# A change to a kernel

A Trainium2 kernel in raw Bass. Each change is traced through the code before it is run; then its result is given, and at the end why.

## The inputs

From the reference program:

~~~python
D_MODEL = 1024
BATCH = 1
SEQ = 1024
DEPTH = 2
DEC_BATCH = 1
DEC_SEQ = 64
PAST_LEN = 128
CHUNK = 64
PLE_DIM = 256
ALPHA = (2 * DEPTH) ** 0.25
BETA = (8 * DEPTH) ** -0.25
NORM_EPS = 1e-5
A_WIDTH = D_MODEL // 2
A_BLOCKS = 8
A_BLOCK_DIM = A_WIDTH // A_BLOCKS
A_CONV = 4
A_C = 8.0
B_HEADS = 4
B_HEAD_DIM = 128
B_WIDTH = B_HEADS * B_HEAD_DIM
B_CONV = 4
C_HEAD_DIM = 64
C_WIDTH = D_MODEL // 2
C_HEADS = C_WIDTH // C_HEAD_DIM
C_DECAY_LORA = 64
C_AAA_LORA = 64
C_GATE_LORA = 128
C_LNX_EPS = 64e-5
C_PROJ = 3 * C_WIDTH + C_DECAY_LORA + C_AAA_LORA + C_GATE_LORA
D_HEADS = 4
D_Q_LORA = 384
D_KV_LORA = 256
D_NOPE = 128
D_ROPE = 64
D_V = 128
D_WIDTH = D_HEADS * D_V
D_PROJ = D_Q_LORA + D_KV_LORA + D_ROPE
MLA_SCALE = (D_NOPE + D_ROPE) ** -0.5
ROPE_THETA = 10000.0
Q_BLOCK = 128
D_FF = 2816
FFN_CONV = 3
IN0 = 2 * A_WIDTH + 4 * B_WIDTH + 2 * B_HEADS
IN1 = C_PROJ + D_PROJ
kernel_name = 'hybrid_streaming_encoder_step'
~~~

The reference program's inputs, by name, type and shape:

~~~text
x_prompt: float32 [1, 1024, 1024]
x_sample: float32 [1, 64, 1024]
state_a_conv: float32 [1, 3, 512]
state_a_h: float32 [1, 512]
state_b_conv: float32 [1, 3, 1536]
state_b_s: float32 [1, 4, 128, 128]
state_c_shift: float32 [1, 1, 1792]
state_c_s: float32 [1, 8, 64, 64]
cache_d_ckv: float32 [1, 128, 256]
cache_d_krope: float32 [1, 128, 64]
state_ffn_conv: float32 [2, 1, 2, 5632]
p_prompt: float32 [2, 1, 1024, 256]
p_sample: float32 [2, 1, 64, 256]
w_in0: float32 [1024, 3080]
a_conv_w: float32 [4, 512]
a_conv_b: float32 [512]
a_w_r: float32 [8, 64, 64]
a_b_r: float32 [512]
a_w_i: float32 [8, 64, 64]
a_b_i: float32 [512]
a_lambda: float32 [512]
b_conv_w: float32 [4, 1536]
b_a_log: float32 [4]
b_dt_bias: float32 [4]
b_norm_g: float32 [128]
w_out0: float32 [1024, 1024]
w_in1: float32 [1024, 2496]
c_mu: float32 [1792]
c_w0: float32 [512]
c_w2: float32 [64, 512]
c_a0: float32 [512]
c_a2: float32 [64, 512]
c_g2: float32 [128, 512]
c_k_k: float32 [512]
c_k_a: float32 [512]
c_r_k: float32 [8, 64]
c_lnx_g: float32 [512]
c_lnx_b: float32 [512]
d_qa_g: float32 [384]
d_w_qb: float32 [384, 768]
d_kva_g: float32 [256]
d_w_kvb: float32 [256, 1024]
w_out1: float32 [1024, 1024]
ln_mix_g: float32 [2, 1024]
ln_mix_b: float32 [2, 1024]
ffn_w_up: float32 [2, 1024, 5632]
ffn_conv_w: float32 [2, 3, 5632]
ffn_conv_b: float32 [2, 5632]
ffn_w_down: float32 [2, 2816, 1024]
ln_ffn_g: float32 [2, 1024]
ln_ffn_b: float32 [2, 1024]
ple_w_gate: float32 [2, 1024, 1024]
ple_b_gate: float32 [2, 1024]
ple_w_proj: float32 [2, 256, 1024]
~~~

## The kernel

This version passes the check below. Parts that the changes do not touch are left out, as marked.

~~~python
def _np():
    import numpy as np
    return np
def column_plan():
    names = [("a_conv_w0", 4), ("a_conv_w1", 4), ("a_conv_w2", 4), ("a_conv_w3", 4)]
    plan, at = {}, 0
    for name, n in [("conv0_w0", 16), ("conv0_w1", 16), ("conv0_w2", 16), ("conv0_w3", 16), ("conv0_b", 16),
                    ("a_b_r", 4), ("a_b_i", 4), ("a_lambda", 4), ("b_norm_g", 1), ("c_mu", 14), ("c_w0", 4), ("c_a0", 4),
                    ("c_k_k", 4), ("c_k_a", 4), ("c_r_k", 4), ("c_lnx_g", 4), ("c_lnx_b", 4), ("d_qa_g", 3), ("d_kva_g", 2)]:
        plan[name] = at
        at += n
    for layer in range(2):
# ... lines 13 to 18 left out
    plan, at = {}, 0
# ... lines 20 to 27 left out
    plan, at = {}, 0
# ... lines 29 to 32 left out
S0, P0, NT = 4, 72, 1096
def lay_out(inp):
# ... lines 35 to 74 left out
    w1 = a["w_in1"]
# ... lines 76 to 91 left out
    def col(v):
        return np.asarray(v).reshape(-1, 128).T
    cp, ncol = column_plan()
    columns = np.zeros((128, ncol), f32)
# ... lines 96 to 113 left out
    sp, nsmall = small_plan()
# ... lines 115 to 145 left out
    inv = (f32(10000.0) ** (-np.arange(32, dtype=f32) / f32(32))).astype(f32)
# ... lines 147 to 167 left out
def gather(r):
    np = _np()
    op, _ = out_plan()
    def rows(v, at, n):
        return np.ascontiguousarray(v[:, :, at:at + n].transpose(2, 1, 0).reshape(1, n, -1))
# ... lines 173 to 178 left out
    for at in (3, 0):
        out.append(rows(conv[:, 0:4], at, 3))
    for at in (1, 0):
        out.append(rows(h, at, 1)[0])
    for at in (3, 0):
# ... lines 184 to 186 left out
    for at in (1, 0):
# ... lines 188 to 193 left out
    for at in (2, 0):
        out.append(np.stack([rows(f[:, i * 44:(i + 1) * 44], at, 2) for i in range(2)]))
    return tuple(out)
def build(nc, io, NU):
# ... lines 198 to 203 left out
    NB, BW = 4, NT // 4
    TILE = NT * 4
    cp, NCOL = column_plan()
# ... lines 207 to 212 left out
    with ctx:
        def sb(name, shape, dt=F32):
            return ctx.enter_context(nc.sbuf_tensor(name, shape, dt))
        def sem(name):
            return ctx.enter_context(nc.semaphore(name))
# ... lines 218 to 220 left out
        COL = sb("COL", [128, NCOL])
        SMALL = sb("SMALL", [128, NSMALL])
        KEPT = sb("KEPT", [128, NKEPT])
        EPS = sb("EPS", [128, 4])
# ... lines 225 to 228 left out
        KOC = [sb("KOC%d" % p, [128, 4]) for p in range(2)]
        base = -(-nc.sbuf_base // 32) * 32
        SLAB = (nc.sbuf_usable_end - base) // 32 * 32
        PS = ctx.enter_context(nc.psum_tensor("PS", [128, 8, 512], F32))
        def at(name, shape, offset, dt=F32):
            assert offset % 32 == 0
            n = 4
            for x in shape[1:]:
                n *= x
            assert offset + n <= SLAB, (name, offset + n, SLAB)
            return nc.alloc_sbuf_tensor_at(name, shape, dt, offset=base + offset)
        XH = at("XH", [128, 8, NT], 0, F32R)
        XL = at("XL", [128, 8, NT], 8 * TILE, F32R)
        AR = 16 * TILE
# ... lines 243 to 293 left out
        place = [AR]
        def room(name, shape, dt=F32):
            t, n = at(name, shape, place[0], dt), 4
            for x in shape[1:]:
                n *= x
            place[0] += -(-n // 32) * 32
            return t
# ... lines 301 to 320 stand in the diff
        def col(name, j=0):
            return COL[:, cp[name] + j:cp[name] + j + 1]
        def col_at(name, j):
            return COL[:, ds(cp[name] + j, 1)]
        BETA = BETA36[:, :].rearrange("p (c h) -> p c h", h=4)
        PSBA = PS[:, 7, 0:72].rearrange("p (c j) -> p c j", j=8)
        def col4(name):
            return COL[:, cp[name]:cp[name] + 4]
# ... lines 329 to 334 stand in the diff
        hi_split, unit_split = sem("hi_split"), sem("unit_split")
        unit_done, part_done = sem("unit_done"), sem("part_done")
        slot_act, slot_dve = sem("slot_act"), sem("slot_dve")
# ... lines 338 to 368 left out
        swapped, kr_done, kr_out, qkv_read = sem("swapped"), sem("kr_done"), sem("kr_out"), sem("qkv_read")
        q_rotated, v_done, v_read = sem("q_rotated"), sem("v_done"), sem("v_read")
        a_scores, a_max, a_probs, a_turned, a_keys, a_keys2 = [sem("a_" + x) for x in (
# ... lines 372 to 377 stand in the diff
            "c_in", "c_pe", "c_act", "c_dve", "c_pool")]
        x_hi, x_lo, x_out, y_out = sem("x_hi"), sem("x_lo"), sem("x_out"), sem("y_out")
        OUT_UNIT, OUT_PART = (24, 108 + 26), (0, 72 + 5)
# ... lines 381 to 384 left out
        class Stages:
            def __init__(self, *names):
                self.index = {n: k + 1 for k, n in enumerate(names)}
                self.count = len(names)
            def at(self, i, name):
                return i * self.count + self.index[name] + 1
            def before(self, i):
                return i * self.count + 1
# ... lines 393 to 406 left out
        class Steps:
# ... lines 408 to 417 left out
            def leave(self, count):
                assert self.n - self.start == self.per, (self.n - self.start, self.per)
                self.n, self.i = self.start + self.per * count, None
        def banks(slot, width=BW):
            return PS[:, 4 * slot:4 * slot + 4, 0:width]
# ... lines 423 to 446 stand in the diff
            return isinstance(j[0], int) and j == C_SAMPLE
        def starts_set(j):
            return isinstance(j[0], int) and j == (0, 0)
# ... lines 450 to 453 left out
        def chunk_columns(j, p):
            if is_sample(j):
                return slice(S0, S0 + 64)
            first = P0 + 64 * p + 128 * j[1]
            return slice(first, first + 64) if isinstance(j[0], int) else ds(128 * j[0] + first, 64)
        def run_chunks(eng, do):
# ... lines 460 to 468 left out
            with eng.Fori(1, 8) as i:
                together(FIRST, (i, 0), 0, SECOND, (i, -1), 1)
                together(FIRST, (i, 0), 1, SECOND, (i, 0), 0)
            together(FIRST, C_SAMPLE, 0, SECOND, (0, 7), 1)
            for x in SECOND:
                do(x, C_SAMPLE, 0)
# ... lines 475 to 482 stand in the diff
            return slice(64 * h, 64 * h + 64)
        PAIR_ID, PAIR_ONES = small("pair_identity", 64), small("pair_ones", 128)
        def flat(x):
            return x[:, :, :].rearrange("p m n -> p (m n)")
# ... lines 487 to 501 left out
        def matmul_unit(slot, ring, first, nk, hi, lo, width=BW):
# ... lines 503 to 513 left out
        def _(sp):
            sp.dma_start(COL[:, :], io["columns"]).then_inc(params_in, 16)
            sp.dma_start(SMALL[:, :], io["small"]).then_inc(params_in, 16)
            for k in range(8):
                sp.dma_start(X32[:, k, :], io["x"][:, k, :]).then_inc(x_in, 16)
            for s in range(2):
                sp.dma_start(RAW[:, s, :], io["units"][s]).then_inc(raw_in[s], 16)
            def load_units(first, last):
                with sp.Fori(first, last) as i:
                    for s in range(2):
                        sp.wait_ge(unit_split, 2 * i + s - 1)
# ... lines 525 to 544 stand in the diff
            sp.wait_ge(outs_done, 16)
        @block.gpsimd
        def _(pool):
            ZERO = EPS[:, 3:4]
            def zeros(h):
                return EPS[half(h), 3:4].unsqueeze(2).to_broadcast([64, 4, 64])
# ... lines 551 to 561 left out
            split_units(0, OUT_UNIT[1] // 2 + 1)
            def c_step(name, j, p):
                if name != "prep1":
# ... lines 565 to 571 stand in the diff
                    last = nc.gpsimd.tensor_tensor(A_B[p][half(h), :, half(h)], ARI[p][half(h), :, 0:64], zeros(h), ALU.add)
                last.then_inc(c_pool[p], 1)
                pool.wait_ge(c_dve[p], C_DVE.at(j, "bs"))
                for h in range(2):
                    last = nc.gpsimd.tensor_tensor(B_B[p][half(h), :, half(h)], B_S[p][half(h), :, :], zeros(h), ALU.add)
                last.then_inc(c_pool[p], 1)
# ... lines 578 to 581 left out
        def _(pe):
            pe.sem_inc(unit_done, 2)
            pe.wait_ge(xl_ready, 8)
            with pe.Fori(0, 12) as i:
                for s in range(2):
                    pe.wait_ge(unit_split, 2 * i + s + 1)
                    pe.wait_ge(slot_act, 2 * i + s + 1)
                    matmul_unit(s, s, 0, 8, XH, XL).then_inc(unit_done, 1)
# ... lines 590 to 716 left out
            def layer_end(l):
                first = OUT_UNIT[l]
# ... lines 719 to 861 left out
            def c_blocks(out, lhs, rhs, more=()):
                terms = [(lhs, rhs)] + list(more)
                for m in range(4):
                    for n, (l, r) in enumerate(terms):
                        last = nc.tensor.matmul(out[:, m, :], l[:, m, :], r if len(r.shape) == 2 else r[:, m, :],
                                                start=n == 0, stop=n == len(terms) - 1)
                return last
# ... lines 869 to 897 stand in the diff
                    pe.wait_ge(c_dve[p], C_DVE.at(j, "rs"))
                    for m in range(4):
                        last = nc.tensor.matmul(k_group(p)[:, m // 2, 192 * (m % 2):192 * (m % 2) + 192], K_B[p][:, m, :],
                                                ARI[p][:, m, :], start=True, stop=True)
                    last.then_inc(s, 1)
                    pe.wait_ge(c_pool[p], C_POOL.at(j, "b"))
# ... lines 904 to 907 left out
                elif name == "prep3":
                    pe.wait_ge(c_act[p], C_ACT.at(j, "kt"))
                    pe.wait_ge(c_dve[p], C_DVE.at(j, "rk"))
                    c_blocks(stacked(p, 1, 0), LM_B[p], PAIR_ID).then_inc(s, 1)
                    c_blocks(stacked(p, 2, 0), V_B[p], PAIR_ID).then_inc(s, 1)
                elif name[0] == "w":
                    pe.wait_ge(c_dve[p], C_DVE.at(j, "lm%d" % level))
                    c_blocks(stacked(p, 1, 0), LM_B[p], TT_S[p]).then_inc(s, 1)
# ... lines 916 to 922 left out
                elif name == "carry1":
# ... lines 924 to 926 left out
                    elif not is_first(j, p):
                        pe.wait_ge(c_dve[1 - p], C_DVE.at(other(j, p), "m"))
                    pe.wait_ge(c_act[p], C_ACT.at(j, "vt"))
                    c_blocks(stacked(p, 1, 0), A_B[p], state, [(AK_B[p], V_S[p])]).then_inc(s, 1)
                elif name == "carry2":
                    pe.wait_ge(c_act[p], C_ACT.at(j, "x"))
                    pe.wait_ge(c_dve[p], C_DVE.at(j, "tt5"))
                    c_blocks(stacked(p, 2, 0), TT_B[p], X_S[p]).then_inc(s, 1)
                elif name == "carry3":
                    pe.wait_ge(c_act[p], C_ACT.at(j, "u"))
                    c_blocks(stacked(p, 3, 0), BT_B[p], U_S[p], [(KT_B[p], V_S[p])]).then_inc(s, 1)
                    if is_sample(j):
                        pe.wait_ge(c_state_set, 1)
                    elif not is_first(j, p):
                        pe.wait_ge(c_act[1 - p], C_ACT.at(other(j, p), "mb"))
# ... lines 942 to 956 stand in the diff
            step = Steps(act, act_step)
            def root(j):
                act.wait_ge(norm_sum, j + 1)
# ... lines 960 to 967 left out
            for k in range(8):
                act.wait_ge(x_in, 128)
                nc.scalar.activation(XH[:, k, :], X32[:, k, :], ACT.Copy).then_inc(xh_ready, 1)
# ... lines 971 to 981 left out
            with act.Fori(0, 8) as i:
                for s in range(2):
# ... lines 984 to 986 left out
                    nc.scalar.activation(rows(XCQ[:, ds(2 * i + s, 1), :].rearrange("p a n -> p (a n)")), banks(s),
                                         ACT.Identity, scale=col_at("conv0_w3", 2 * i + s),
                                         bias=col_at("conv0_b", 2 * i + s)).then_inc(slot_act, 1)
# ... lines 990 to 1048 left out
            def prepare(i, p, n=128):
# ... lines 1050 to 1062 left out
                for h in range(4):
                    last = nc.scalar.activation(KO[p][:, h, :], PS[:, b + 3, 128 * h:128 * h + 128], ACT.Copy,
                                                scale=KOC[p][:, h:h + 1])
# ... lines 1066 to 1121 left out
            def norm(n, gain, bias):
# ... lines 1123 to 1136 left out
            def chunk(l, g, unit, first=False):
                for t in range(4):
# ... lines 1139 to 1144 left out
                    nc.scalar.activation(rows(CB[:, t, :]), banks(t % 2), ACT.Identity, scale=col_at("ffn_w2%d" % l, f),
                                         bias=col_at("ffn_b%d" % l, f)).then_inc(up_read, 1)
# ... lines 1147 to 1154 left out
            def layer_end(l):
                first, part = OUT_UNIT[l], OUT_PART[l]
# ... lines 1157 to 1218 left out
            for slot in range(2):
                act.wait_ge(m_sum, 3 + 2 * slot)
                nc.scalar.activation(rows(RSD[slot][:, :]), banks(slot), ACT.Sqrt, bias=EPS[:, 1:2],
                                     scale=1 / 384 if slot == 0 else 1 / 256).then_inc(m_root, 1)
# ... lines 1223 to 1268 left out
            def scaled(i, hh, n):
# ... lines 1270 to 1274 left out
                nc.scalar.activation(OB[0:nq, g, :], PS[0:nq, 6, 0:128], ACT.Copy, scale=AST[g][0:nq, 2:3]).then_inc(a_scaled, 1)
                act.wait_ge(a_back, s + 1)
                nc.scalar.activation(XH[:, ds(2 * i + hh + 4, 1), t0:t0 + own].rearrange("p a n -> p (a n)"), PS[:, 7, 0:own],
                                     ACT.Copy).then_inc(a_hi, 1)
            order = [(hh, n) for hh in range(2) for n in range(STEPS)]
            with act.Fori(0, 2) as i:
# ... lines 1281 to 1286 left out
                for x, (hh, n) in enumerate(order):
                    if x + 1 < len(order):
                        probs(i, *order[x + 1])
                    keys(i, hh, n)
                    scaled(i, hh, n)
# ... lines 1292 to 1321 stand in the diff
                    for h in range(2):
                        last = nc.scalar.activation(BT_B[p][half(h), :, half(h)], per_head(4 * p + 3)[half(h), :, 64:128],
                                                    ACT.Copy, scale=-1.0)
                    last.then_inc(s, 1)
                    act.wait_ge(c_dve[p], C_DVE.at(j, "rk"))
# ... lines 1327 to 1331 left out
                elif name == "prep3":
                    act.wait_ge(c_pe[p], C_PE.at(j, "vt"))
                    nc.scalar.activation(V_S[p][:, :, :], stacked(p, 2, 0), ACT.Copy).then_inc(s, 1)
# ... lines 1335 to 1337 left out
                elif name[0] == "w":
                    act.wait_ge(c_pe[p], C_PE.at(j, "lw%d" % level))
                    nc.scalar.activation(W_S[p][:, :, :], stacked(p, 1, 0), ACT.Copy).then_inc(s, 1)
# ... lines 1341 to 1344 left out
                elif name == "carry1":
                    act.wait_ge(c_pe[p], C_PE.at(j, "x"))
                    nc.scalar.activation(X_S[p][:, :, :], stacked(p, 1, 0), ACT.Copy).then_inc(s, 1)
                elif name == "carry2":
                    act.wait_ge(c_pe[p], C_PE.at(j, "u"))
                    nc.scalar.activation(U_S[p][:, :, :], stacked(p, 2, 0), ACT.Copy).then_inc(s, 1)
                elif name == "carry3":
                    if is_sample(j):
                        act.wait_ge(c_state_in, 16)
                        act.wait_ge(c_pe[1], C_PE.at((0, 7), "o"))
                        for h in range(2):
# ... lines 1356 to 1390 stand in the diff
            act.dma_start(io["y"], Y[:, :, :]).then_inc(y_out, 16)
            act.wait_ge(y_out, 16)
            act.wait_ge(kr_out, 16)
        @block.vector
        def _(dve):
            step = Steps(dve, dve_step)
            dve.sem_inc(conv_done, 2)
            for n, e in enumerate((1e-5, 1e-6, 64e-5, 0.0)):
                nc.vector.memset(EPS[:, n:n + 1], e).then_inc(eps_set, 1)
            for k in range(8):
                dve.wait_ge(xh_ready, k + 1)
                nc.vector.tensor_tensor(XL[:, k, :], X32[:, k, :], XH[:, k, :], ALU.subtract).then_inc(xl_ready, 1)
            dve.wait_ge(params_in, 32)
            step(nc.vector.tensor_copy(WBAH[:, :], small("w_beta_alpha", 64)))
            nc.vector.tensor_tensor(WBAL[:, :], small("w_beta_alpha", 64), WBAH[:, :], ALU.subtract).then_inc(ba_split, 1)
# ... lines 1406 to 1553 left out
            def norm(n):
# ... lines 1555 to 1562 left out
                def lo(k):
# ... lines 1564 to 1610 left out
            def layer_end(l):
                first = OUT_UNIT[l]
# ... lines 1613 to 1726 left out
            def low_out(i, hh, n):
# ... lines 1728 to 1731 left out
                nc.vector.tensor_tensor(XL[:, m, t0:t0 + own].rearrange("p a n -> p (a n)"), PS[:, 7, 0:own],
                                        XH[:, m, t0:t0 + own].rearrange("p a n -> p (a n)"), ALU.subtract).then_inc(a_hi, 1)
# ... lines 1734 to 1743 left out
            def level_blocks(l, p):
                for h in range(2):
                    mask = SMALL[half(h), sp_["level"] + 128 * l + 64 * h:sp_["level"] + 128 * l + 64 * h + 64]
                    last = nc.vector.tensor_tensor(LM_B[p][half(h), :, half(h)], stacked(p, 0, 0)[half(h), :, :],
                                                   pairs_of(mask), ALU.mult)
                return last
# ... lines 1750 to 1786 stand in the diff
                elif name == "prep2":
                    dve.wait_ge(c_pe[p], C_PE.at(j, "l"))
                    level_blocks(0, p).then_inc(s, 1)
                    dve.wait_ge(s, C_DVE.at(j, "lm0"))
                    nc.vector.tensor_tensor(TA_B[p][:, :, :], heads_of(IDENT), LM_B[p][:, :, :], ALU.subtract).then_inc(s, 1)
                    dve.wait_ge(c_pe[p], C_PE.at(j, "bg"))
# ... lines 1793 to 1816 left out
                elif name[0] == "t":
                    dve.wait_ge(c_pe[p], C_PE.at(j, "tt%d" % level))
                    nc.vector.tensor_tensor(TT_S[p][:, :, :], TT_S[p][:, :, :], stacked(p, 2, 0), ALU.subtract).then_inc(s, 1)
                    nc.vector.tensor_tensor(TA_B[p][:, :, :], TA_B[p][:, :, :], per_head(4 * p + 3), ALU.subtract).then_inc(s, 1)
                    level_blocks(level + 1, p).then_inc(s, 1)
                elif name == "carry2":
                    dve.wait_ge(c_act[p], C_ACT.at(j, "u"))
# ... lines 1824 to 1826 left out
                elif name == "carry3":
# ... lines 1828 to 1830 left out
                    dve.wait_ge(c_pe[p], C_PE.at(j, "m"))
                    if not is_first(j, p):
                        dve.wait_ge(c_act[1 - p], C_ACT.at(other(j, p), "mb"))
                    nc.vector.tensor_tensor(state[:, :, :], state[:, :, :], stacked(p, 3, 0), ALU.add).then_inc(s, 1)
# ... lines 1835 to 1856 stand in the diff
            step(nc.vector.memset(RUN[:, :], 1.0))
            nc.vector.memset(RUN[:, :].rearrange("p (c t) -> p c t", t=64)[:, :, 0:1], 0.0)
# ... lines 1859 to 1871 stand in the diff
def kernel(**inputs):
    import numpy as np
    import concourse.bacc as bacc
# ... lines 1875 to 1877 left out
    arrays, io = {}, {}
    for name, v in lay_out(inputs).items():
        arrays["in_" + name] = v
        io[name] = nc.dram_tensor("in_" + name, v.shape, mybir.dt.float32, kind="ExternalInput").ap()
    for name, shape in outputs().items():
        io[name] = nc.dram_tensor("out_" + name, shape, mybir.dt.float32, kind="ExternalOutput").ap()
# ... lines 1884 to 1886 left out
~~~

## The check

Each version is built for the chip and then run in the instruction-level simulator with its race detector on. The run must end, and the outputs must be finite and agree with the reference within bounds. A version can fail by a data race, a semaphore race, a deadlock, NaN or inf, wrong values, a read of memory that it has not written, or a refusal by the build. The simulator fills memory that was never written with NaN and refuses most reads of bytes that still belong to an earlier tile.

## Change 1, to the kernel above

~~~diff
--- before.py
+++ after.py
@@ -301,20 +301,27 @@
         def both(name, *shape):
             return [room("%s%d" % (name, p), [128, *shape]) for p in range(2)]
         LORA = room("LORA", [128, 2, 512])
+        WG = room("WG", [128, 2, NT])
+        RKV, PREP, BG, NORM = both("RKV", 3, NT), both("PREP", 4, NT), both("BG", 2, NT), both("NORM", NT)
+        K2R, SIGR, KKR, KKAR, BONUSR, GR = 0, 1, 2, 3, 0, 1
+        place[0] = AR
         RUN = room("RUN", [128, 256])
         MS = [room("MS%d" % n, [128, 4, 64]) for n in range(2)]
         MB = room("MB", [128, 4, 128])
-        CIN = both("CIN", 14, 64)
-        CUM, SA, CG, KKN, K2, BONUS, CT = [both(x, 4, 64) for x in ("CUM", "SA", "CG", "KKN", "K2", "BONUS", "CT")]
-        TW, SX = both("TW", 64), both("SX", 64)
+        CIN = both("CIN", 24, 64)
         A_B, B_B, K_B, V_B, LM_B, W_B, TA_B, AK_B, BT_B, KT_B, VT_B = [both(x, 4, 128) for x in (
             "A_B", "B_B", "K_B", "V_B", "LM_B", "W_B", "TA_B", "AK_B", "BT_B", "KT_B", "VT_B")]
         ARI = both("ARI", 4, 192)
         B_S, PI_S, TT_S, W_S, RB_S, RK_S, V_S = [both(x, 4, 64) for x in (
             "B_S", "PI_S", "TT_S", "W_S", "RB_S", "RK_S", "V_S")]
         PX = both("PX", 4, 65)
-        TT_B, U_B, X_S, U_S, CO = V_B, K_B, W_S, B_S, K2
+        TT_B, U_B, X_S, U_S = V_B, K_B, W_S, B_S
         ZEROED = [x[p] for x in (A_B, B_B, K_B, V_B, LM_B, W_B, AK_B, BT_B, KT_B, VT_B) for p in range(2)] + [MB]
+        TAIL = SLAB // 32 * 32
+        CO = at("CO", [128, 4, NT], TAIL - 4 * TILE)
+        assert place[0] <= TAIL - 4 * TILE, (place[0], TAIL - 4 * TILE)
+        place[0] = AR
+        BGL, SQC, INC = both("BGL", 2, NT), both("SQC", NT), both("INC", NT)
         def small(name, n, first=0):
             return SMALL[:, sp_[name] + first:sp_[name] + first + n]
         IDENT, ONES, UPPER = small("identity", 128), small("ones", 128), small("upper", 128)
@@ -329,6 +336,8 @@
         GATE = nc.dram_tensor("gate_rows", [4, 128, NT], F32).ap()
         XROW = nc.dram_tensor("x_rows", [128, 8, NT], F32).ap()
         CROW = nc.dram_tensor("c_rows", [14, 128, NT], F32).ap()
+        PROW = nc.dram_tensor("prepared_rows", [16, 128, NT], F32).ap()
+        BROW = nc.dram_tensor("bonus_gate_rows", [8, 128, NT], F32).ap()
         ZROW = nc.dram_tensor("z_rows", [4, 128, NT], F32).ap()
         params_in, x_in = sem("params_in"), sem("x_in")
         raw_in = [sem("raw_in0"), sem("raw_in1")]
@@ -372,6 +381,10 @@
             "scores", "max", "probs", "turned", "keys", "keys2")]
         a_out, a_inv, a_scaled, a_back, a_hi, q_staged = [sem("a_" + x) for x in (
             "out", "inv", "scaled", "back", "hi", "staged")]
+        e_wg, wg_ready, e_in, e_out = sem("e_wg"), sem("wg_ready"), [sem("e_in0"), sem("e_in1")], [sem("e_out0"), sem("e_out1")]
+        e_pe, e_act, e_dve, f_mean, f_var, f_act, f_dve = [sem(x) for x in (
+            "e_pe", "e_act", "e_dve", "f_mean", "f_var", "f_act", "f_dve")]
+        f_in = [sem("f_in0"), sem("f_in1")]
         c_ready, lora_in, c_state_in, c_state_set, c_state_out = [sem(x) for x in (
             "c_ready", "lora_in", "c_state_in", "c_state_set", "c_state_out")]
         c_in, c_pe, c_act, c_dve, c_pool = [[sem("%s%d" % (x, p)) for p in range(2)] for x in (
@@ -423,24 +436,27 @@
         def rows(x, width=BW):
             return x.rearrange("p (b n) -> p b n", n=width)
         C_LEVELS = range(1, 6)
-        FIRST = ["rows1", "rows2", "rows3", "rows4", "prep1", "prep2", "prep3", "w1", "t1", "w2", "t2"]
-        SECOND = ["w3", "t3", "w4", "t4", "w5", "t5", "carry1", "carry2", "carry3", "end1", "end2", "end3"]
+        FIRST = ["prep1", "prep2", "prep3", "w1", "t1", "w2", "t2", "w3"]
+        SECOND = ["t3", "w4", "t4", "w5", "t5", "carry1", "carry2", "carry3"]
         class ChunkStages:
             def __init__(self, *names):
                 self.index = {n: k + 1 for k, n in enumerate(names)}
                 self.count = len(names)
             def at(self, j, name):
                 return j[0] * self.count + (self.index[name] + self.count * j[1])
-        C_PE = ChunkStages("w", "a", "g", "norm", "bonus", "l", "kg", "bg", "mt", "vt",
-                           *[x + str(l) for l in C_LEVELS for x in (("lw", "ta", "tt") if l < 5 else ("lw", "tt"))], "x", "u", "m", "o",
-                           "mean", "var")
-        C_ACT = ChunkStages("tanh", "sx", "c", "a", "g", "square", "ln", "inv", "px", "pi", "bt", "kt", "vs", "vt",
-                            *[x + str(l) for l in C_LEVELS for x in ("ws", "wb")[:2 - (l == 5)]], "x", "u", "o", "mb",
-                            "square2", "ln2", "inv2", "affine", "hi")
-        C_DVE = ChunkStages("kk0", "scan", "k2a", "k2b", "k2", "kk", "b", "rk0", "rkk", "bonus", "as", "bs", "kb", "rs",
-                            "lm0", "ta0", "rb", "ak", "rk", "tt0", "lm1",
+        C_PE = ChunkStages("l", "kg", "bg", "mt", "vt",
+                           *[x + str(l) for l in C_LEVELS for x in (("lw", "ta", "tt") if l < 5 else ("lw", "tt"))],
+                           "x", "u", "m", "o")
+        C_ACT = ChunkStages("px", "pi", "bt", "kt", "vs", "vt",
+                            *[x + str(l) for l in C_LEVELS for x in ("ws", "wb")[:2 - (l == 5)]], "x", "u", "o", "mb")
+        C_DVE = ChunkStages("scan", "as", "bs", "kb", "rs", "lm0", "ta0", "rb", "ak", "rk", "tt0", "lm1",
                             *[x for l in C_LEVELS for x in ["tt%d" % l] + (["ta%d" % l, "lm%d" % (l + 1)] if l < 5 else [])],
-                            "u", "m0", "m", "centred", "scaled", "plus", "gated", "lo")
+                            "u", "m0", "m")
+        E_PE = Stages("w", "a", "g", "norm", "bonus")
+        E_ACT = Stages("w", "a", "g", "square", "ln", "inv")
+        E_DVE = Stages("kk0", "k2a", "k2", "kk", "b", "rkk", "bonus")
+        F_ACT = Stages("square", "ln", "inv", "affine", "hi")
+        F_DVE = Stages("centred", "scaled", "plus", "gated", "lo")
         C_POOL = ChunkStages("v", "a", "b")
         C_SAMPLE = (0, 8)
         def is_sample(j):
@@ -475,8 +491,6 @@
         DECAY = 0.6065306597126334
         def stacked(p, n, half):
             return PS[:, 4 * p + n, 256 * half:256 * half + 256].rearrange("p (m n) -> p m n", m=4)
-        def cols_of(name):
-            return COL[:, cp[name]:cp[name] + 4].unsqueeze(2).to_broadcast([128, 4, 64])
         def pairs_of(x, n=64):
             return x.unsqueeze(1).to_broadcast([x.shape[0], 4, n])
         def half(h):
@@ -525,20 +539,44 @@
                         sp.dma_start(RAW[:, s, :], io["units"][ds(2 * i + s, 1), :, :].rearrange("a p n -> p (a n)"))\
                           .then_inc(raw_in[s], 16)
             load_units(1, OUT_UNIT[1] // 2 + 2)
-            def load_chunk(j, p, columns):
-                sp.wait_ge(c_pool[p], C_POOL.at(j, "v"))
-                sp.wait_ge(c_dve[p], C_DVE.at(j, "rs"))
-                sp.dma_start(CIN[p][:, :, :], CROW[:, :, columns].rearrange("a p n -> p a n")).then_inc(c_in[p], 16)
             sp.wait_ge(a_hi, 73)
+            sp.dma_start(WG[:, :, :], CROW[12:14, :, :].rearrange("k p n -> p k n")).then_inc(e_wg, 16)
+            sp.dma_start(LORA[:, :, :], io["w_lora"]).then_inc(lora_in, 16)
+            def load_rows(m):
+                sp.dma_start(RKV[m % 2][:, :, :], CROW[0:12, :, :].rearrange("(k m) p n -> m p k n", m=4)[m])\
+                  .then_inc(e_in[m % 2], 16)
+            load_rows(0)
+            load_rows(1)
+            for m in range(4):
+                sp.wait_ge(e_dve, E_DVE.at(m, "bonus") - 1)
+                sp.wait_ge(e_act, E_ACT.at(m, "g") - 1)
+                sp.dma_start(PROW.rearrange("(k m) p n -> m p k n", m=4)[m], PREP[m % 2][:, :, :]).then_inc(e_out[m % 2], 16)
+                sp.dma_start(BROW.rearrange("(k m) p n -> m p k n", m=4)[m], BG[m % 2][:, :, :]).then_inc(e_out[m % 2], 16)
+                if m < 2:
+                    load_rows(m + 2)
             for p in range(2):
-                sp.dma_start(CIN[p][:, :, :], CROW[:, :, chunk_columns((0, 0), p)].rearrange("a p n -> p a n"))\
-                  .then_inc(c_in[p], 16)
-            sp.dma_start(LORA[:, :, :], io["w_lora"]).then_inc(lora_in, 16)
+                sp.wait_ge(e_out[p], 64)
+            def load_tokens(p, columns):
+                for first, rows_of in ((0, CROW[0:4]), (4, CROW[8:12]), (8, PROW)):
+                    n = rows_of.shape[0]
+                    sp.dma_start(CIN[p][:, first:first + n, :], rows_of[:, :, columns].rearrange("a p n -> p a n"))\
+                      .then_inc(c_in[p], 16)
             sp.dma_start(MS[1][:, :, :], io["s_c"]).then_inc(c_state_in, 16)
+            for p in range(2):
+                load_tokens(p, chunk_columns((0, 0), p))
             with sp.Fori(0, 7) as i:
                 for p in range(2):
-                    load_chunk((i, 0), p, chunk_columns((i, 1), p))
-            load_chunk((0, 7), 0, chunk_columns(C_SAMPLE, 0))
+                    sp.wait_ge(c_pool[p], C_POOL.at((i, 0), "v"))
+                    sp.wait_ge(c_dve[p], C_DVE.at((i, 0), "rs"))
+                    load_tokens(p, chunk_columns((i, 1), p))
+            sp.wait_ge(c_pool[0], C_POOL.at((0, 7), "v"))
+            sp.wait_ge(c_dve[0], C_DVE.at((0, 7), "rs"))
+            load_tokens(0, chunk_columns(C_SAMPLE, 0))
+            sp.wait_ge(c_act[0], C_ACT.at(C_SAMPLE, "mb"))
+            for m in range(4):
+                if m >= 2:
+                    sp.wait_ge(f_dve, F_DVE.at(m - 2, "gated") - 1)
+                sp.dma_start(BGL[m % 2][:, :, :], BROW.rearrange("(k m) p n -> m p k n", m=4)[m]).then_inc(f_in[m % 2], 16)
             load_units(OUT_UNIT[1] // 2 + 2, NU // 2)
             sp.wait_ge(kept_ready, 1)
             sp.dma_start(io["kept"], KEPT[:, :]).then_inc(outs_done, 16)
@@ -565,7 +603,7 @@
                     return
                 pool.wait_ge(c_act[p], C_ACT.at(j, "px"))
                 for h in range(2):
-                    last = nc.gpsimd.tensor_tensor(V_B[p][half(h), :, half(h)], CIN[p][half(h), 8:12, :], zeros(h), ALU.add)
+                    last = nc.gpsimd.tensor_tensor(V_B[p][half(h), :, half(h)], CIN[p][half(h), 4:8, :], zeros(h), ALU.add)
                 last.then_inc(c_pool[p], 1)
                 pool.wait_ge(c_dve[p], C_DVE.at(j, "as"))
                 for h in range(2):
@@ -869,29 +907,7 @@
             def c_step(name, j, p):
                 b, s = 4 * p, c_pe[p]
                 level = int(name[1:]) if name[0] in "wt" else 0
-                if name == "rows1":
-                    pe.wait_ge(c_act[p], C_ACT.at(j, "tanh"))
-                    for m in range(4):
-                        last = nc.tensor.matmul(stacked(p, 1, 0)[:, m, :], LORA[0:64, 0, 128 * m:128 * m + 128],
-                                                TW[p][0:64, :], start=True, stop=True)
-                    last.then_inc(s, 1)
-                    for m in range(4):
-                        last = nc.tensor.matmul(stacked(p, 2, 0)[:, m, :], LORA[64:128, 0, 128 * m:128 * m + 128],
-                                                CIN[p][64:128, 12, :], start=True, stop=True)
-                    last.then_inc(s, 1)
-                elif name == "rows2":
-                    pe.wait_ge(c_act[p], C_ACT.at(j, "sx"))
-                    for m in range(4):
-                        last = nc.tensor.matmul(stacked(p, 3, 0)[:, m, :], LORA[:, 1, 128 * m:128 * m + 128], SX[p][:, :],
-                                                start=True, stop=True)
-                    last.then_inc(s, 1)
-                elif name == "rows3":
-                    pe.wait_ge(c_act[p], C_ACT.at(j, "square"))
-                    nc.tensor.matmul(PS[:, b + 1, 0:256], PAIR_ONES, flat(CT[p]), start=True, stop=True).then_inc(s, 1)
-                elif name == "rows4":
-                    pe.wait_ge(c_dve[p], C_DVE.at(j, "rkk"))
-                    nc.tensor.matmul(PS[:, b + 2, 0:256], PAIR_ONES, flat(CT[p]), start=True, stop=True).then_inc(s, 1)
-                elif name == "prep2":
+                if name == "prep2":
                     pe.wait_ge(c_pool[p], C_POOL.at(j, "a"))
                     pe.wait_ge(c_dve[p], C_DVE.at(j, "bs"))
                     c_blocks(stacked(p, 0, 0), A_B[p], B_S[p]).then_inc(s, 1)
@@ -942,15 +958,46 @@
                     pe.wait_ge(c_dve[p], C_DVE.at(j, "u"))
                     c_blocks(stacked(p, 1, 0), MB, ARI[p][:, :, 64:128], [(U_B[p], RB_S[p]), (VT_B[p], RK_S[p])])\
                         .then_inc(s, 1)
-                elif name == "end1":
-                    pe.wait_ge(c_act[p], C_ACT.at(j, "o"))
-                    nc.tensor.matmul(PS[:, b, 0:256], PAIR_ONES, flat(CO[p]), start=True, stop=True).then_inc(s, 1)
-                elif name == "end2":
-                    pe.wait_ge(c_act[p], C_ACT.at(j, "square2"))
-                    nc.tensor.matmul(PS[:, b, 0:256], PAIR_ONES, flat(CT[p]), start=True, stop=True).then_inc(s, 1)
+            def e_product(m, use, lhs, rhs, partitions):
+                for n in range(NB):
+                    last = nc.tensor.matmul(PS[:, 4 * ((5 * m + use) % 2) + n, 0:BW], lhs, rhs[partitions, n * BW:(n + 1) * BW],
+                                            start=True, stop=True)
+                return last
+            whole = slice(0, 128)
+            pe.wait_ge(a_hi, 73)
             pe.wait_ge(lora_in, 16)
-            pe.wait_ge(a_hi, 73)
+            pe.wait_ge(wg_ready, 2)
+            for m in range(4):
+                if m:
+                    pe.wait_ge(e_act, E_ACT.at(m - 1, "ln") - 1)
+                e_product(m, 0, LORA[0:64, 0, 128 * m:128 * m + 128], WG[:, 0, :], half(0)).then_inc(e_pe, 1)
+                if m:
+                    pe.wait_ge(e_dve, E_DVE.at(m - 1, "bonus") - 1)
+                e_product(m, 1, LORA[64:128, 0, 128 * m:128 * m + 128], WG[:, 0, :], half(1)).then_inc(e_pe, 1)
+                pe.wait_ge(e_act, E_ACT.at(m, "w") - 1)
+                e_product(m, 2, LORA[:, 1, 128 * m:128 * m + 128], WG[:, 1, :], whole).then_inc(e_pe, 1)
+                pe.wait_ge(e_act, E_ACT.at(m, "square") - 1)
+                e_product(m, 3, PAIR_ONES, NORM[m % 2], whole).then_inc(e_pe, 1)
+                pe.wait_ge(e_dve, E_DVE.at(m, "rkk") - 1)
+                e_product(m, 4, PAIR_ONES, NORM[m % 2], whole).then_inc(e_pe, 1)
+            pe.wait_ge(e_dve, E_DVE.at(3, "bonus") - 1)
             run_chunks(pe, c_step)
+            pe.wait_ge(c_act[0], C_ACT.at(C_SAMPLE, "mb"))
+            for m in range(5):
+                if m < 4:
+                    if m:
+                        pe.wait_ge(f_dve, F_DVE.at(m - 1, "centred") - 1)
+                    for n in range(NB):
+                        last = nc.tensor.matmul(PS[:, n, 0:BW], PAIR_ONES, CO[:, m, n * BW:(n + 1) * BW], start=True, stop=True)
+                    last.then_inc(f_mean, 1)
+                if m:
+                    pe.wait_ge(f_act, F_ACT.at(m - 1, "square") - 1)
+                    if m > 1:
+                        pe.wait_ge(f_act, F_ACT.at(m - 2, "ln") - 1)
+                    for n in range(NB):
+                        last = nc.tensor.matmul(PS[:, 4 + n, 0:BW], PAIR_ONES, SQC[(m - 1) % 2][:, n * BW:(n + 1) * BW],
+                                                start=True, stop=True)
+                    last.then_inc(f_var, 1)
             layer_end(1)
         @block.scalar
         def _(act):
@@ -1292,30 +1339,10 @@
             def c_step(name, j, p):
                 s = c_act[p]
                 level = int(name[1:]) if name[0] in "wt" else 0
-                if name == "rows1":
-                    act.wait_ge(c_in[p], 16 * j[0] + 16 + 16 * j[1])
-                    nc.scalar.activation(TW[p][0:64, :], CIN[p][0:64, 12, :], ACT.Tanh).then_inc(s, 1)
-                    nc.scalar.activation(SX[p][:, :], CIN[p][:, 13, :], ACT.Sigmoid).then_inc(s, 1)
-                elif name == "rows2":
-                    for kind, out, bias, bank in (("w", CUM, "c_w0", 1), ("a", SA, "c_a0", 2)):
-                        act.wait_ge(c_pe[p], C_PE.at(j, kind))
-                        for m in range(4):
-                            last = nc.scalar.activation(out[p][:, m, :], stacked(p, bank, 0)[:, m, :], ACT.Sigmoid,
-                                                        bias=col(bias, m))
-                        last.then_inc(s, 1)
-                    act.wait_ge(c_pe[p], C_PE.at(j, "g"))
-                    nc.scalar.activation(CG[p][:, :, :], stacked(p, 3, 0), ACT.Copy).then_inc(s, 1)
-                    act.wait_ge(c_dve[p], C_DVE.at(j, "kk0"))
-                    nc.scalar.activation(CT[p][:, :, :], KKN[p][:, :, :], ACT.Square).then_inc(s, 1)
-                elif name == "rows3":
-                    act.wait_ge(c_pe[p], C_PE.at(j, "norm"))
-                    nc.scalar.activation(CT[p][:, :, :], stacked(p, 1, 0), ACT.Ln, bias=EPS[:, 1:2]).then_inc(s, 1)
-                    act.wait_ge(s, C_ACT.at(j, "ln"))
-                    nc.scalar.activation(CT[p][:, :, :], CT[p][:, :, :], ACT.Exp, scale=-0.5).then_inc(s, 1)
-                elif name == "rows4":
+                if name == "prep1":
                     act.wait_ge(c_dve[p], C_DVE.at(j, "scan"))
-                    nc.scalar.activation(PX[p][:, :, 1:65], CUM[p][:, :, :], ACT.Exp, scale=-DECAY).then_inc(s, 1)
-                    nc.scalar.activation(PI_S[p][:, :, :], CUM[p][:, :, :], ACT.Exp, scale=DECAY).then_inc(s, 1)
+                    nc.scalar.activation(PX[p][:, :, 1:65], CIN[p][:, 12:16, :], ACT.Exp, scale=-DECAY).then_inc(s, 1)
+                    nc.scalar.activation(PI_S[p][:, :, :], CIN[p][:, 12:16, :], ACT.Exp, scale=DECAY).then_inc(s, 1)
                 elif name == "prep2":
                     act.wait_ge(c_pe[p], C_PE.at(j, "bg"))
                     act.wait_ge(c_dve[p], C_DVE.at(j, "rb"))
@@ -1356,35 +1383,54 @@
                             last = nc.scalar.activation(MB[half(h), :, half(h)], MS[1][half(h), :, :], ACT.Copy)
                         last.then_inc(c_state_set, 1)
                     act.wait_ge(c_pe[p], C_PE.at(j, "o"))
-                    nc.scalar.activation(CO[p][:, :, :], stacked(p, 1, 0), ACT.Copy).then_inc(s, 1)
+                    nc.scalar.activation(CO[:, :, chunk_columns(j, p)], stacked(p, 1, 0), ACT.Copy).then_inc(s, 1)
                     act.wait_ge(c_dve[p], C_DVE.at(j, "m"))
                     for h in range(2):
                         last = nc.scalar.activation(MB[half(h), :, half(h)], MS[is_sample(j)][half(h), :, :], ACT.Copy)
                     last.then_inc(s, 1)
-                elif name == "end1":
-                    act.wait_ge(c_dve[p], C_DVE.at(j, "centred"))
-                    nc.scalar.activation(CT[p][:, :, :], CO[p][:, :, :], ACT.Square).then_inc(s, 1)
-                elif name == "end2":
-                    act.wait_ge(c_pe[p], C_PE.at(j, "var"))
-                    nc.scalar.activation(CT[p][:, :, :], stacked(p, 0, 0), ACT.Ln, bias=EPS[:, 2:3], scale=1 / 64).then_inc(s, 1)
-                    act.wait_ge(s, C_ACT.at(j, "ln2"))
-                    nc.scalar.activation(CT[p][:, :, :], CT[p][:, :, :], ACT.Exp, scale=-0.5).then_inc(s, 1)
-                elif name == "end3":
-                    act.wait_ge(c_dve[p], C_DVE.at(j, "scaled"))
-                    for m in range(4):
-                        last = nc.scalar.activation(CO[p][:, m, :], CO[p][:, m, :], ACT.Identity, scale=col("c_lnx_g", m),
-                                                    bias=col("c_lnx_b", m))
-                    last.then_inc(s, 1)
-                    act.wait_ge(c_dve[p], C_DVE.at(j, "gated"))
-                    nc.scalar.activation(XH[:, 0:4, chunk_columns(j, p)], CO[p][:, :, :], ACT.Copy).then_inc(s, 1)
             act.wait_ge(a_hi, 73)
+            act.wait_ge(e_wg, 16)
+            nc.scalar.activation(WG[0:64, 0, :], WG[0:64, 0, :], ACT.Tanh).then_inc(wg_ready, 1)
+            nc.scalar.activation(WG[:, 1, :], WG[:, 1, :], ACT.Sigmoid).then_inc(wg_ready, 1)
+            for m in range(4):
+                p = m % 2
+                if m >= 2:
+                    act.wait_ge(e_out[p], 32)
+                act.wait_ge(e_pe, E_PE.at(m, "w") - 1)
+                nc.scalar.activation(rows(PREP[p][:, SIGR, :]), banks((5 * m) % 2), ACT.Sigmoid, bias=col("c_w0", m))\
+                  .then_inc(e_act, 1)
+                act.wait_ge(e_pe, E_PE.at(m, "a") - 1)
+                nc.scalar.activation(rows(PREP[p][:, KKAR, :]), banks((5 * m + 1) % 2), ACT.Sigmoid, bias=col("c_a0", m))\
+                  .then_inc(e_act, 1)
+                act.wait_ge(e_pe, E_PE.at(m, "g") - 1)
+                nc.scalar.activation(rows(BG[p][:, GR, :]), banks((5 * m + 2) % 2), ACT.Copy).then_inc(e_act, 1)
+                act.wait_ge(e_dve, E_DVE.at(m, "kk0") - 1)
+                nc.scalar.activation(NORM[p][:, :], PREP[p][:, KKR, :], ACT.Square).then_inc(e_act, 1)
+                act.wait_ge(e_pe, E_PE.at(m, "norm") - 1)
+                nc.scalar.activation(rows(NORM[p][:, :]), banks((5 * m + 3) % 2), ACT.Ln, bias=EPS[:, 1:2]).then_inc(e_act, 1)
+                act.wait_ge(e_act, E_ACT.at(m, "ln") - 1)
+                nc.scalar.activation(NORM[p][:, :], NORM[p][:, :], ACT.Exp, scale=-0.5).then_inc(e_act, 1)
             act.wait_ge(c_ready, 1)
             run_chunks(act, c_step)
+            def f_ln(m):
+                act.wait_ge(f_var, m + 1)
+                nc.scalar.activation(rows(INC[m % 2][:, :]), banks(1), ACT.Ln, bias=EPS[:, 2:3], scale=1 / 64).then_inc(f_act, 1)
+                act.wait_ge(f_act, F_ACT.at(m, "ln") - 1)
+                nc.scalar.activation(INC[m % 2][:, :], INC[m % 2][:, :], ACT.Exp, scale=-0.5).then_inc(f_act, 1)
+                act.wait_ge(f_dve, F_DVE.at(m, "scaled") - 1)
+                nc.scalar.activation(CO[:, m, :], CO[:, m, :], ACT.Identity, scale=col("c_lnx_g", m),
+                                     bias=col("c_lnx_b", m)).then_inc(f_act, 1)
+                act.wait_ge(f_dve, F_DVE.at(m, "gated") - 1)
+                nc.scalar.activation(XH[:, m, :], CO[:, m, :], ACT.Copy).then_inc(f_act, 1)
+            for m in range(4):
+                act.wait_ge(f_dve, F_DVE.at(m, "centred") - 1)
+                nc.scalar.activation(SQC[m % 2][:, :], CO[:, m, :], ACT.Square).then_inc(f_act, 1)
+                f_ln(m)
             for n, (out, p, j) in enumerate((("s_c_p", 1, (0, 7)), ("s_c_s", 0, C_SAMPLE))):
                 act.wait_ge(c_dve[p], C_DVE.at(j, "m"))
                 act.dma_start(io[out], MS[n][:, :, :]).then_inc(c_state_out, 16)
             act.wait_ge(c_state_out, 32)
-            act.wait_ge(c_dve[0], C_DVE.at(C_SAMPLE, "lo"))
+            act.wait_ge(f_dve, F_DVE.at(3, "lo") - 1)
             act.dma_start(XR[:, :, :], XROW).then_inc(x_back, 16)
             layer_end(1)
             act.wait_ge(gate_added, 20)
@@ -1750,37 +1796,16 @@
             def c_step(name, j, p):
                 s = c_dve[p]
                 level = int(name[1:]) if name[0] in "wt" else 0
-                r, k, v = [CIN[p][:, 4 * n:4 * n + 4, :] for n in range(3)]
-                if name == "rows2":
-                    if not starts_set(j):
-                        dve.wait_ge(s, C_DVE.at((j[0], j[1] - 1), "lo"))
-                    dve.wait_ge(c_in[p], 16 * j[0] + 16 + 16 * j[1])
-                    nc.vector.tensor_tensor(KKN[p][:, :, :], k, cols_of("c_k_k"), ALU.mult).then_inc(s, 1)
-                elif name == "rows3":
-                    dve.wait_ge(c_act[p], C_ACT.at(j, "c"))
-                    nc.vector.tensor_tensor_scan(flat(CUM[p]), RUN[:, :], flat(CUM[p]), 0.0, ALU.mult, ALU.add).then_inc(s, 1)
-                    dve.wait_ge(c_act[p], C_ACT.at(j, "a"))
-                    nc.vector.scalar_tensor_tensor(K2[p][:, :, :], SA[p][:, :, :], -1.0, k, ALU.add, ALU.mult).then_inc(s, 1)
-                    dve.wait_ge(s, C_DVE.at(j, "k2a"))
-                    nc.vector.tensor_tensor(K2[p][:, :, :], K2[p][:, :, :], cols_of("c_k_a"), ALU.mult).then_inc(s, 1)
-                    dve.wait_ge(s, C_DVE.at(j, "k2b"))
-                    nc.vector.tensor_tensor(K2[p][:, :, :], K2[p][:, :, :], k, ALU.add).then_inc(s, 1)
-                    dve.wait_ge(c_act[p], C_ACT.at(j, "inv"))
-                    nc.vector.tensor_tensor(KKN[p][:, :, :], KKN[p][:, :, :], CT[p][:, :, :], ALU.mult).then_inc(s, 1)
-                    dve.wait_ge(s, C_DVE.at(j, "kk"))
-                    nc.vector.tensor_tensor(SA[p][:, :, :], KKN[p][:, :, :], SA[p][:, :, :], ALU.mult).then_inc(s, 1)
-                    nc.vector.tensor_tensor(CT[p][:, :, :], r, K2[p][:, :, :], ALU.mult).then_inc(s, 1)
-                    dve.wait_ge(s, C_DVE.at(j, "rk0"))
-                    nc.vector.tensor_tensor(CT[p][:, :, :], CT[p][:, :, :], cols_of("c_r_k"), ALU.mult).then_inc(s, 1)
-                elif name == "rows4":
-                    dve.wait_ge(c_pe[p], C_PE.at(j, "bonus"))
-                    nc.vector.tensor_tensor(BONUS[p][:, :, :], stacked(p, 2, 0), v, ALU.mult).then_inc(s, 1)
-                elif name == "prep1":
+                r, k, kk, kka = [CIN[p][:, n:n + 4, :] for n in (0, 8, 16, 20)]
+                if name == "prep1":
+                    dve.wait_ge(c_in[p], 48 * j[0] + 48 + 48 * j[1])
+                    decay = CIN[p][:, 12:16, :].rearrange("p m n -> p (m n)")
+                    nc.vector.tensor_tensor_scan(decay, RUN[:, :], decay, 0.0, ALU.mult, ALU.add).then_inc(s, 1)
                     dve.wait_ge(c_act[p], C_ACT.at(j, "pi"))
-                    nc.vector.tensor_tensor(ARI[p][:, :, 0:64], KKN[p][:, :, :], PX[p][:, :, 0:64], ALU.mult).then_inc(s, 1)
-                    nc.vector.tensor_tensor(B_S[p][:, :, :], SA[p][:, :, :], PI_S[p][:, :, :], ALU.mult).then_inc(s, 1)
+                    nc.vector.tensor_tensor(ARI[p][:, :, 0:64], kk, PX[p][:, :, 0:64], ALU.mult).then_inc(s, 1)
+                    nc.vector.tensor_tensor(B_S[p][:, :, :], kka, PI_S[p][:, :, :], ALU.mult).then_inc(s, 1)
                     for h in range(2):
-                        last = nc.vector.tensor_tensor(K_B[p][half(h), :, half(h)], K2[p][half(h), :, :],
+                        last = nc.vector.tensor_tensor(K_B[p][half(h), :, half(h)], k[half(h), :, :],
                                                        PI_S[p][half(h), :, :], ALU.mult)
                     last.then_inc(s, 1)
                     nc.vector.tensor_tensor(ARI[p][:, :, 64:128], r, PX[p][:, :, 1:65], ALU.mult).then_inc(s, 1)
@@ -1835,22 +1860,28 @@
                     dve.wait_ge(s, C_DVE.at(j, "m0"))
                     nc.vector.tensor_tensor(state[:, :, :], state[:, :, :], PX[p][:, :, 64:65].to_broadcast([128, 4, 64]),
                                             ALU.mult).then_inc(s, 1)
-                elif name == "end1":
-                    dve.wait_ge(c_pe[p], C_PE.at(j, "mean"))
-                    nc.vector.scalar_tensor_tensor(CO[p][:, :, :], stacked(p, 0, 0), -1 / 64, CO[p][:, :, :],
-                                                   ALU.mult, ALU.add).then_inc(s, 1)
-                elif name == "end2":
-                    dve.wait_ge(c_act[p], C_ACT.at(j, "inv2"))
-                    nc.vector.tensor_tensor(CO[p][:, :, :], CO[p][:, :, :], CT[p][:, :, :], ALU.mult).then_inc(s, 1)
-                elif name == "end3":
-                    dve.wait_ge(c_act[p], C_ACT.at(j, "affine"))
-                    nc.vector.tensor_tensor(CO[p][:, :, :], CO[p][:, :, :], BONUS[p][:, :, :], ALU.add).then_inc(s, 1)
-                    dve.wait_ge(s, C_DVE.at(j, "plus"))
-                    nc.vector.tensor_tensor(CO[p][:, :, :], CO[p][:, :, :], CG[p][:, :, :], ALU.mult).then_inc(s, 1)
-                    dve.wait_ge(c_act[p], C_ACT.at(j, "hi"))
-                    where = chunk_columns(j, p)
-                    nc.vector.tensor_tensor(XL[:, 0:4, where], CO[p][:, :, :], XH[:, 0:4, where], ALU.subtract).then_inc(s, 1)
             dve.wait_ge(a_hi, 73)
+            for m in range(4):
+                p = m % 2
+                r, k, v = [RKV[p][:, n, :] for n in range(3)]
+                kk, k2, kka, x = PREP[p][:, KKR, :], PREP[p][:, K2R, :], PREP[p][:, KKAR, :], NORM[p][:, :]
+                dve.wait_ge(e_in[p], 16 * (m // 2) + 16)
+                if m >= 2:
+                    dve.wait_ge(e_out[p], 32)
+                nc.vector.tensor_scalar(kk, k, col("c_k_k", m), None, ALU.mult).then_inc(e_dve, 1)
+                dve.wait_ge(e_act, E_ACT.at(m, "a") - 1)
+                nc.vector.scalar_tensor_tensor(k2, kka, -1.0, k, ALU.add, ALU.mult).then_inc(e_dve, 1)
+                dve.wait_ge(e_dve, E_DVE.at(m, "k2a") - 1)
+                nc.vector.scalar_tensor_tensor(k2, k2, col("c_k_a", m), k, ALU.mult, ALU.add).then_inc(e_dve, 1)
+                dve.wait_ge(e_act, E_ACT.at(m, "inv") - 1)
+                nc.vector.tensor_tensor(kk, kk, x, ALU.mult).then_inc(e_dve, 1)
+                dve.wait_ge(e_dve, E_DVE.at(m, "kk") - 1)
+                nc.vector.tensor_tensor(kka, kk, kka, ALU.mult).then_inc(e_dve, 1)
+                nc.vector.scalar_tensor_tensor(x, r, col("c_r_k", m), k2, ALU.mult, ALU.mult).then_inc(e_dve, 1)
+                dve.wait_ge(e_pe, E_PE.at(m, "bonus") - 1)
+                nc.vector.tensor_tensor(rows(BG[p][:, BONUSR, :]), banks((5 * m + 4) % 2), rows(v), ALU.mult).then_inc(e_dve, 1)
+            for p in range(2):
+                dve.wait_ge(e_out[p], 64)
             for x in ZEROED:
                 nc.vector.memset(x[:, :, :], 0.0)
             step(nc.vector.memset(MS[0][:, :, :], 0.0))
@@ -1859,13 +1890,25 @@
             for p in range(2):
                 nc.vector.memset(PX[p][:, :, 0:1], 1.0)
                 nc.vector.tensor_copy(ARI[p][:, :, 128:192], pairs_of(PAIR_ID))
-            for x in (XH, XL):
-                nc.vector.memset(x[:, 0:4, 0:S0].bitcast(F32), 0.0)
-                nc.vector.memset(x[:, 0:4, S0 + 64:P0].bitcast(F32), 0.0)
+            nc.vector.memset(CO[:, :, 0:S0], 0.0)
+            nc.vector.memset(CO[:, :, S0 + 64:P0], 0.0)
             nc.vector.engine_nop().then_inc(c_ready, 1)
             dve.wait_ge(c_ready, 1)
             run_chunks(dve, c_step)
-            dve.wait_ge(c_dve[0], C_DVE.at(C_SAMPLE, "lo"))
+            for m in range(4):
+                o = CO[:, m, :]
+                dve.wait_ge(f_mean, m + 1)
+                nc.vector.scalar_tensor_tensor(rows(o), banks(0), -1 / 64, rows(o), ALU.mult, ALU.add).then_inc(f_dve, 1)
+                dve.wait_ge(f_act, F_ACT.at(m, "inv") - 1)
+                nc.vector.tensor_tensor(o, o, INC[m % 2][:, :], ALU.mult).then_inc(f_dve, 1)
+                dve.wait_ge(f_in[m % 2], 16 * (m // 2) + 16)
+                dve.wait_ge(f_act, F_ACT.at(m, "affine") - 1)
+                nc.vector.tensor_tensor(o, o, BGL[m % 2][:, BONUSR, :], ALU.add).then_inc(f_dve, 1)
+                dve.wait_ge(f_dve, F_DVE.at(m, "plus") - 1)
+                nc.vector.tensor_tensor(o, o, BGL[m % 2][:, GR, :], ALU.mult).then_inc(f_dve, 1)
+                dve.wait_ge(f_act, F_ACT.at(m, "hi") - 1)
+                nc.vector.tensor_tensor(XL[:, m, :], o, XH[:, m, :], ALU.subtract).then_inc(f_dve, 1)
+            dve.wait_ge(f_dve, F_DVE.at(3, "lo") - 1)
             dve.sem_inc(mix_ready[1], 4)
             layer_end(1)
             nc.vector.engine_nop().then_inc(kept_ready, 1)
~~~

### Trace

1. Hunks in order.
- Layout: adds `WG`, `RKV`, `PREP`, `BG`, `NORM` after `LORA`. `place[0] = AR` then restarts the room for `RUN`, `MS`, `MB`, a 24-row `CIN` and the chunk tiles. `CO` goes at the slab's tail, and a second `place[0] = AR` places `BGL`, `SQC`, `INC`.
- DRAM: adds `PROW` and `BROW`.
- Semaphores: adds `e_*` and `f_*`.
- Stage lists: `FIRST` and `SECOND` shrink to 8 names each (`w3` moves to `FIRST`); `E_*` and `F_*` appear.
- `cols_of` goes.
- SP: row loads, stores to `PROW`/`BROW`, three DMAs per chunk into `CIN`, `BGL` loads.
- Pool: `V_B` reads `CIN` rows 4:8.
- PE: rows/end steps go; a five-product loop over m and a mean/variance loop come in.
- ACT: the matching E and F loops; `CO` is written per chunk.
- DVE: the E loop, memsets of `CO` pads, the F loop.

2. Stage counts. `Stages.at(i, n)` gives i*count + index + 1, so `at - 1` counts increments from zero. DVE issues kk0, k2a, k2, kk, b, rkk, bonus, which is seven; ACT issues w, a, g, square, ln, inv, which is six; PE issues five. F has five on each of ACT and DVE. All agree.

3. PSUM in the E loop: the group is `(5 * m + use) % 2`. For m=0 the groups are 0,1,0,1,0; for m=1 they are 1,0,1,0,1. Product w(1) takes group 1, last read by ln(0), which PE waits for. Product a(1) takes group 0, last read by DVE bonus(0), also waited for. Products g and norm wait for w and square, and bonus waits for rkk, which follows inv and hence g. Each matmul is 274 columns within one bank. Closed.

4. `NORM` and `PREP` reuse: can square(2) overwrite `NORM[0]` under PE's bonus(0)? Square(2) waits for kk0(2), which DVE issues after its own wait for bonus(0). `PREP[0]` at m=2 is guarded by `act.wait_ge(e_out[p], 32)` and DVE's equal wait. Neither can be met by the stores of m=2, since those are issued after bonus(2). Closed. The Trainium skill's DMA page warns that two DMAs sharing a semaphore are complete only at the full sum; 32 and 64 are full sums.

5. Values in E: `k2 = ((a-1)*k)*c_k_a + k`, `kka = kk*a` after k2a has read `a`, `x = r*c_r_k*k2`. These are the old formulas. DVE's RAW pairs are covered by waits on k2a and kk; the kk wait also covers k2.

6. Rows in `CIN`: 0:4 is CROW r, 4:8 is CROW[8:12] = v, 8:12 is k2, 12:16 is sig, 16:20 is kk, 20:24 is kka. The readers use 0, 8, 16, 20, 12:16, and Pool uses 4:8. Each set is three DMAs, 48. The sample is (0,8): 48+384 = 432, and p=0 receives nine sets, 432. Closed.

7. E to chunk overlay: `RUN`, `MS`, `MB`, `CIN` lie over `LORA`, `WG`, `RKV`. SP waits for `e_out[p]` 64 on both p; those stores follow bonus(3) and g(3). DVE waits for the same before its memsets. Closed.

8. Chunk j+1 against chunk j on one p, now that the wait on "lo" is gone. ACT reaches px(j+1) after its own wait for PE "o"(j), so `ARI`, `K_B` (also `U_B`) and `B_S` (also `U_S`) are written afterwards. The `CIN` reload waits for Pool "v" and DVE "rs"; "rs" follows "pi". PE "l"(j+1) waits for "bs"(j+1), after ACT has read "o"(j). Closed.

9. Space: the E set is 4096+8768+26304+35072+17536+8768 = 100544 bytes past AR = 70144, ending at 170688. The chunk set is 85056, ending at 155200, below `CO` by an assertion. The slab's exact size is in lines left out, but the former set already took 99392.

10. F loop. Mean(m) into banks 0..3 waits for centred(m-1). Var(m-1) waits for square(m-1) and ln(m-2). `SQC` and `INC` alternate and are released through `f_var` and "scaled". `BGL[m % 2]` is reloaded after gated(m-2), and f_in is 16 then 32. No cycle appears: ACT's f_ln(m) needs var(m); PE's mean(m+1), issued before it, needs only centred(m).

11. F overlay: what lives under `BGL[0]`? After the second `place[0] = AR`, `BGL[0]` covers AR+0 to AR+8768. After the first one, `RUN` covers AR+0..1024, `MS[0]` AR+1024..2048, `MS[1]` AR+2048..3072, `MB` AR+3072..5120 and `CIN[0]` begins at 5120. So both state tiles lie under `BGL[0]`. Which other tiles are dead is clear: `RUN`, `MB` and `CIN` have no reader after the sample's "mb". Is `MS` dead?

12. `MS` has a later reader: `act.dma_start(io[out], MS[n][:, :, :]).then_inc(c_state_out, 16)` writes `s_c_p` and `s_c_s`. On ACT it stands after `for m in range(4)` with `f_ln(m)`. SP issues `BGL[0]` for m=0 right after `sp.wait_ge(c_act[0], C_ACT.at(C_SAMPLE, "mb"))`, before the F loop can finish.

13. Can the state dump go first on some schedule? ACT passes `f_ln(0)` only after `f_dve` gated(0); DVE gated(0) follows `dve.wait_ge(f_in[m % 2], 16)`, met only when the first `BGL[0]` load has landed. The m=2 load has likewise landed before gated(2). So on every schedule the dump reads bonus and gate rows, not the states.

14. Does the race detector object first? DVE's last write "m" precedes ACT's "mb", which SP waits for before loading. The load precedes the dump through f_in, DVE and f_dve. Every pair is ordered, so this is neither a data race nor a semaphore race. The bytes were written and are the finite `BROW` data, so there is no NaN from this.

15. Lesser point: the pad columns of `XH`/`XL` now carry (bias + bonus)*gate instead of zero. Whether later lines use those pads is in lines left out.

16. Ranking: the overwritten `MS` is certain on every schedule, ordered and finite. Both `s_c_p` and `s_c_s` should come out as bonus/gate rows and disagree with the reference. The rest of the synchronisation closes, so the forecast is wrong values.

Verdict before the run: it gives wrong values (chance of passing: 4 in 100).

### Result

The version read memory that it had not written, or went out of bounds.

~~~text
RuntimeError: Attempt to read data for sbuf tensor MS0_152 (id: 127) accessed memory that's potentially conflicting with
  - BGL0_198 (line 239, 
~~~

## Trying a fix

Steps 11 to 13 found this fault. The message's `MS0_152` is `MS[0]`, read by the `s_c_p` dump, and `BGL0_198` is `BGL[0]` loaded over AR+1024 to AR+2048. The simulator refuses that read before values are compared; the message is cut after `line 239`.

~~~diff
--- before.py
+++ after.py
@@ -308,4 +308,5 @@
         RUN = room("RUN", [128, 256])
         MS = [room("MS%d" % n, [128, 4, 64]) for n in range(2)]
+        MS_END = place[0]
         MB = room("MB", [128, 4, 128])
         CIN = both("CIN", 24, 64)
@@ -321,5 +322,5 @@
         CO = at("CO", [128, 4, NT], TAIL - 4 * TILE)
         assert place[0] <= TAIL - 4 * TILE, (place[0], TAIL - 4 * TILE)
-        place[0] = AR
+        place[0] = MS_END
         BGL, SQC, INC = both("BGL", 2, NT), both("SQC", NT), both("INC", NT)
         def small(name, n, first=0):
~~~

`BGL`, `SQC` and `INC` now fill AR+3072 to AR+38144, so neither `MS` tile is touched before its dump. The end stays inside the chunk set, below `CO`. The extra 3072 bytes reach the rest of `LM_B` and the start of `W_B[0]`, which have no reader after the sample's "mb". The main risk is a hidden one: the pads of `XH` and `XL` are no longer zero, and left-out lines may depend on them. Chance of passing: 80 in 100.

The patched version passed the check.

The pass confirms that keeping the `MS` tiles clear of `BGL`, `SQC` and `INC` is enough for the check; it does not show how a chip behaves, where the patched version was not run. The patch cures the fault. It adds no wait and keeps the whole change. What it gives up is 3072 bytes of overlap. Issuing the state dumps and waiting for `c_state_out` before SP's `BGL` loads would be another place to mend.

## Why change 1 failed

The check's text says that the simulator refuses most reads of bytes that still belong to an earlier tile. The message shows the same refusal the other way round: a read through `MS[0]`, placed first, of bytes that `BGL[0]` has since taken. So two tiles may share bytes if waits order their accesses and nothing reads the new tile's bytes through the covered one or the covered tile's bytes through the new one, and a chain of waits that puts such a read later does not help.

Before the change these lines needed no such care. There was no second placement after the chunk tiles, and `room` only moved `place[0]` upward past `MS`, so the late state dump met no newer tile.

A chip would be harmed too (not run): by the code's order, `s_c_p` and `s_c_s` would receive bonus rows.

The trace in hindsight. Steps 11 to 13 reached the cause; step 14 stopped short: "The bytes were written and are the finite `BROW` data, so there is no NaN from this." That sentence is true, but the step tested for races and NaN alone, and step 16's forecast of wrong values, built on it, was false: the refusal comes before any output is compared.

Step 13 says the dump reads "bonus and gate rows". `BONUSR` is 0 and its row spans bytes 0 to 4384, so both state tiles lie within bonus alone.

Step 9 offers "the former set already took 99392" as support. That is less than the new 100544, and `CO` behind the chunk set needs a slab of at least 172736, so the old total proves neither fits. The build got past both.

Step 15's pads, no longer zero, stay the same in the patched version, which passed.

To carry over. When a change restarts an allocation offset so that new tiles lie over old ones, find the last reader of each covered tile, output DMAs included. If that read follows the new write and finds the new tile's bytes still in place, expect this checker to refuse the read itself, even when it is ordered and finite.
